# A change to a kernel

A Trainium2 kernel in raw Bass. Each change is traced through the code before it is run; then its result is given, and at the end why.

## The inputs

From the reference program:

~~~python
D_MODEL = 1024
BATCH = 1
SEQ = 512
DEPTH = 2
ATTN_HEADS = 8
HEAD_DIM = 64
ATTN_WIDTH = ATTN_HEADS * HEAD_DIM
DILATED_PATTERNS = ((128, 1), (512, 4), (2048, 16))
REL_BUCKETS = 32
REL_MAX_DISTANCE = 1024
SSD_HEADS = 16
SSD_HEADDIM = 64
SSD_INNER = SSD_HEADS * SSD_HEADDIM
SSD_GROUPS = 2
SSD_STATE = 128
SSD_XBC = SSD_INNER + 2 * SSD_GROUPS * SSD_STATE
SSD_CONV = 7
SSD_CHUNK = 128
SC_WIDTH = 512
SC_CONV = 3
MIX_WIDTH = ATTN_WIDTH + SSD_INNER + SC_WIDTH
N_IN = 3 * ATTN_WIDTH + SSD_INNER + SSD_XBC + 2 * SSD_HEADS + 3 * SC_WIDTH
D_FF = 2816
FFN_CONV = 3
EPS = 1e-6
NEG_INF = -1e30
kernel_name = "hybrid_dilated_ssd_shortconv_encoder"
_drawn_inputs = setup_inputs
def setup_inputs(seed: int = 0) -> dict:
    key = jax.random.key(seed)
    ks = jax.random.split(key, 24)
    nrm = lambda k, shape: jax.random.normal(k, shape, jnp.float32)
    dt0 = jnp.exp(jax.random.uniform(ks[8], (DEPTH, 2, SSD_HEADS), jnp.float32,
                                     math.log(1e-3), math.log(1e-1)))
    return {
        "x": nrm(ks[0], (BATCH, SEQ, D_MODEL)),
        "rel_table": 0.5 * nrm(ks[1], (REL_BUCKETS, ATTN_HEADS)),
        "norm1_g": 1.0 + 0.1 * nrm(ks[2], (DEPTH, D_MODEL)),
        "w_in": nrm(ks[3], (DEPTH, D_MODEL, N_IN)) * D_MODEL ** -0.5,
        "q_norm_g": 1.0 + 0.1 * nrm(ks[4], (DEPTH, HEAD_DIM)),
        "k_norm_g": 1.0 + 0.1 * nrm(ks[5], (DEPTH, HEAD_DIM)),
        "ssd_conv_w": nrm(ks[6], (DEPTH, SSD_CONV, SSD_XBC)) * SSD_CONV ** -0.5,
        "ssd_conv_b": 0.01 * nrm(ks[7], (DEPTH, SSD_XBC)),
        "ssd_dt_bias": dt0 + jnp.log(-jnp.expm1(-dt0)),
        "ssd_a_log": jnp.log(jax.random.uniform(ks[9], (DEPTH, 2, SSD_HEADS), jnp.float32, 1.0, 16.0)),
        "ssd_d": 1.0 + 0.1 * nrm(ks[10], (DEPTH, SSD_HEADS)),
        "ssd_norm_g": 1.0 + 0.1 * nrm(ks[11], (DEPTH, SSD_INNER)),
        "sc_conv_w": nrm(ks[12], (DEPTH, SC_CONV, SC_WIDTH)) * SC_CONV ** -0.5,
        "sc_conv_b": 0.01 * nrm(ks[13], (DEPTH, SC_WIDTH)),
        "w_out": nrm(ks[14], (DEPTH, MIX_WIDTH, D_MODEL)) * MIX_WIDTH ** -0.5,
        "norm2_g": 1.0 + 0.1 * nrm(ks[15], (DEPTH, D_MODEL)),
        "ffn_w_up": nrm(ks[16], (DEPTH, D_MODEL, 2 * D_FF)) * D_MODEL ** -0.5,
        "ffn_conv_w": nrm(ks[17], (DEPTH, FFN_CONV, 2 * D_FF)) * FFN_CONV ** -0.5,
        "ffn_conv_b": 0.01 * nrm(ks[18], (DEPTH, 2 * D_FF)),
        "ffn_w_down": nrm(ks[19], (DEPTH, D_FF, D_MODEL)) * D_FF ** -0.5,
    }
def setup_inputs(seed=0):
    import zlib
    import numpy as np
    out = dict(_drawn_inputs(seed))
    spreads = {}
    factors = {'q_norm_g': 6.744,
     'k_norm_g': 5.996,
     'ssd_conv_b': 3.958,
     'sc_conv_b': 8.0,
     'ffn_conv_b': 6.478}
    for name, (base, spread) in spreads.items():
        noise = np.random.default_rng([zlib.crc32(name.encode()), seed]).standard_normal(out[name].shape)
        drawn = base * np.exp(spread * noise) if base else spread * noise
        out[name] = __import__('jax').numpy.asarray(drawn.astype(out[name].dtype))
    for name, factor in factors.items():
        out[name] = (out[name] * factor).astype(out[name].dtype)
    return out
~~~

## The kernel

This version passes the check below. Parts that the changes do not touch are left out, as marked.

~~~python
import math
from contextlib import ExitStack
import numpy as np
import concourse.bass as bass
from concourse import mybir
F32, F32R = mybir.dt.float32, mybir.dt.float32r
ACT, ALU = mybir.ActivationFunctionType, mybir.AluOpType
P = 128
D_MODEL, SEQ, DEPTH = 1024, 512, 2
HEADS, HEAD_DIM = 8, 64
PATTERNS = ((128, 1), (512, 4), (2048, 16))
BUCKETS, MAX_DISTANCE = 32, 1024
SSD_HEADS, SSD_GROUPS = 16, 2
# ... lines 14 to 20 left out
DOWN_C = -(-FF_T // KT)
# ... lines 22 to 36 left out
PA_N = _at
CONSTS = ("ident", "ones", "le", "ge", "gt", "lt", "headones")
OUT_ORDER = [(m, j) for j in range(2) for m in range(6)] + [(m, j) for m in (6, 7) for j in range(2)]
XBC_ORDER = (8, 9, 10, 11, 0, 1, 2, 3, 4, 5, 6, 7)
CHUNKS = ([("qk", n) for n in range(8)] + [("dt", 0)] + [("v", j) for j in range(4)] + [("xbc", n) for n in XBC_ORDER]
          + [("sc", j) for j in range(12)] + [("z", t) for t in range(8)] + [("o1", m) for m in range(8)]
          + [("o2", m) for m in range(8)] + [("up", j) for j in range(2 * FF_T)] + [("dn", i) for i in range(DOWN_C * KT)])
NCH = len(CHUNKS)
POS = {c: i for i, c in enumerate(CHUNKS)}
SLOTS = CHUNKS[POS["sc", 0]:POS["o2", 0]]
TILES = ([("qk", n) for n in range(8)] + [("dt", 0)] + [("xbc", n) for n in XBC_ORDER] + [("sc", j) for j in range(12)]
         + [("z", t) for t in range(8)] + [("o1", m) for m in range(8)] + [("o2", h) for h in range(16)] + [("up", j) for j in range(2 * FF_T)] + [("down", m) for m in range(KT)])
def _tile_banks():
# ... lines 50 to 56 stand in the diff
        used[last] += 1
    return place, used
TILE_BANK, BANK_USES = _tile_banks()
XBC_BANK7 = sum(TILE_BANK["xbc", n][0] == 7 for n in XBC_ORDER)
UNITS = 4 * HEADS
PAIRS = UNITS // 2
BLOCKS_BEFORE = [11 * (p + 1) // 2 for p in range(PAIRS)]
LAST_PAIR = {n: min(p for p in range(PAIRS) if BLOCKS_BEFORE[p] >= KT * n) for n in range(1, 12)}
def head_of(u):
    return 2 * (u // 8) + u % 2, u % 8 // 2
GROUP_AT = (2, 14)
ROWS_AT = {GROUP_AT[h // 8] + 3 + h % 8: h for h in range(SSD_HEADS)}
PAIR_AT = {GROUP_AT[t // 4] + 5 + 2 * (t % 4): t for t in range(SSD_HEADS // 2)}
NORMS = ("norm1", "ssd0", "ssd1", "norm2")
class Count:
    def __init__(self, handle, per, now):
        self.handle, self.per, self.now = handle, per, now
    def at(self, k):
        return self.handle, self.now[0] * self.per + k
class Steps:
    def __init__(self, eng, sem):
        self.eng, self.sem, self.n = eng, sem, 0
    def __call__(self, ins):
        ins.then_inc(self.sem, 1)
        self.n += 1
        self.eng.wait_ge(self.sem, self.n)
def build_trunk(nc, a):
    ctx = ExitStack()
    now = [0]
    def sb(name, shape, dt=F32):
        return ctx.enter_context(nc.sbuf_tensor(f"sb_{name}", shape, dt))
    def region(name, kb, *parts):
        found = {}
        for n, at, shape, dt in parts:
            assert at * 1024 + 4 * math.prod(shape[1:]) <= kb * 1024, n
            with ExitStack() as st:
                if at:
                    st.enter_context(nc.sbuf_tensor(f"pad_{n}", [P, int(at * 256)], F32))
# ... lines 95 to 97 left out
    def sem(name, per=0):
        return Count(ctx.enter_context(nc.semaphore(name)), per, now)
# ... lines 100 to 150 left out
    XT, SIN, BT, CS, EA, CB, E = (rm[n] for n in ("x_tok", "s_in", "b_tok", "cs", "exp_cs", "cb", "e"))
    HEAD_E = (E[:, 0, :, :], E[:, 1, :, :], SQ[:, :, :])
    SCC, CX, SCA, SCP, Z = (rm[n] for n in ("sc_c", "sc_cx", "sc_acc", "sc_prod", "z"))
# ... lines 154 to 160 left out
    BANK = ctx.enter_context(nc.psum_tensor("banks", [P, 8, SEQ], F32))
    def bank(i):
        return BANK[:, i, :]
    scratch = nc.dram_tensor("bias_rows", [HEADS, COPIES, REL], F32).ap()
    con_landed, setup_landed = sem("con_landed"), sem("setup_landed")
    gains_landed, par_landed = sem("gains_landed"), sem("par_landed")
    x_landed = [sem(f"x_landed{i}") for i in range(4)]
    x_stored = sem("x_stored")
    sel_done, eps_done = sem("sel_done"), sem("eps_done")
    bias_mm, bias_row = sem("bias_mm"), sem("bias_row")
    bias_stored = sem("bias_stored")
    bias_landed = [sem(f"bias_landed{i}", 32) for i in range(4)]
    w_landed = [sem("w_landed0"), sem("w_landed1")]
    w_hi, w_lo, w_used = sem("w_hi", NCH), sem("w_lo", NCH), sem("w_used", NCH)
    evac = {b: sem(f"evac{b}", BANK_USES[b]) for b in BANK_USES}
    dve_step = sem("dve_step")
    sq_done, sq_added, ss_done = sem("sq_done", 16), sem("sq_added", 14), sem("ss_done", 4)
    ln_done, root_done, square_done = sem("ln_done", 4), sem("root_done", 4), sem("square_done", 1)
    n_hi, n_lo = sem("n_hi", 16), sem("n_lo", 16)
    y_sq, y_tree, y_hi, y_lo = sem("y_sq", 8), sem("y_tree", 4), sem("y_hi", 8), sem("y_lo", 8)
    x_part, x_added, o2_first = sem("x_part", 8), sem("x_added", 8), sem("o2_first", 8)
    qk_sq, qk_ss, qk_ln, qk_root, qk_norm = (sem(n, 8) for n in ("qk_sq_done", "qk_ss", "qk_ln", "qk_root", "qk_norm"))
    qk_high, qk_low = sem("qk_high", 8), sem("qk_low", 8)
    dt_row, r_col = sem("dt_row", 1), sem("r_col", 1)
    xbc_scaled, up_scaled, sca_scaled = sem("xbc_scaled", 12), sem("up_scaled", 2 * FF_T), sem("sca_scaled", 4)
    v_copied = sem("v_copied", 4)
    tap_first, tap_done, silu_done = sem("tap_first", 12), sem("tap_done", 12 * 5), sem("silu_done", 3)
    cx_tap, sca_done, sc_hi, sc_lo = sem("cx_tap", 4), sem("sca_done", 8), sem("sc_hi_done", 4), sem("sc_lo_done", 4)
    at_qk, at_neg, at_exp, at_p = (sem(n, UNITS) for n in ("at_qk", "at_neg", "at_exp", "at_p"))
    at_tr, at_ptc = sem("at_tr", UNITS), sem("at_ptc", UNITS)
    at_pv, at_hi, at_lo = sem("at_pv", UNITS), sem("at_hi", 4), sem("at_lo", 4)
    dt_tr, dt_x, dt_e, dt_w, dt_ln, a_exp, dt_done, lndt_done, da_done = (
        sem(n, 1) for n in ("dt_tr", "dt_x", "dt_e", "dt_w", "dt_ln", "a_exp", "dt_done", "lndt_done", "da_done"))
    cs_mm, cs_row, cs_hi, cs_lo, cs_tr, cs_col, dec_mm, dec_exp, ws_done = (
        sem(n, 1) for n in ("cs_mm", "cs_row", "cs_hi_done", "cs_lo_done", "cs_tr", "cs_col", "dec_mm", "dec_exp", "ws_done"))
    tok_tr, tok_copied = sem("tok_tr", 10), sem("tok_copied", 10)
    cb_mm, cb_done, xs_done, st_mm, sin_done = sem("cb_mm", 2), sem("cb_done", 4), sem("xs_done", 12), sem("st_mm", 12), sem("sin_done", 12)
    ab_mm, seg_read, seg_done, e_done, ea_done, g_done, gs_done, y_mm = (
        sem(n, SSD_HEADS) for n in ("ab_mm", "seg_read", "seg_done", "e_done", "ea_done", "g_done", "gs_done", "y_mm"))
    yo_mm, y_read, t_read, z_copied, y_comb = (sem(n, 8) for n in ("yo_mm", "y_read", "t_read", "z_copied", "y_comb"))
    z_done = sem("z_done", 2)
    ff_tap, ff_silu, ff_hi, ff_lo = sem("ff_tap", 2 * FF_T), sem("ff_silu_done", FF_T), sem("ff_hi_done", FF_T), sem("ff_lo_done", FF_T)
    def head_e(h):
        return HEAD_E[h % 8 % 3]
    def par(col, n=1):
        return PAR[:, now[0], col:col + n]
    def column(d, h):
        return d * DIR + h
    def direction_chunk(j):
        d, i = j % 2, j // 2
        return d, (i if d == 0 else QT - 1 - i)
    block = ctx.enter_context(nc.Block())
    @block.sync
    def _(sp):
# ... lines 215 to 229 left out
        for layer in range(DEPTH):
            now[0] = layer
            for pos, (kind, i) in enumerate(CHUNKS):
                if kind == "dt":
                    g = layer * NCH + pos
                    sp.wait_ge(w_lo.handle, g - 1)
                    sp.dma_start(W[:, g % 2, 0:512].rearrange("p (a n) -> p a n", a=2),
                                 a["w_dt"][2 * layer:2 * layer + 2, :, :].rearrange("a p n -> p a n"))\
                        .then_inc(w_landed[g % 2].handle, 16)
                elif kind in ("o1", "o2"):
                    load(pos, a["w_out"], layer * 2 * KT + OUT_ORDER.index((i, int(kind[1]) - 1)))
                elif kind == "up":
                    load(pos, a["w_up"], layer * 2 * FF_T + i)
                elif kind == "dn":
                    last = i % DOWN_C == DOWN_C - 1
                    load(pos, a["w_down"], layer * DOWN_C * KT + i, (FF_T - (DOWN_C - 1) * KT) * P if last else CHUNK)
                else:
                    first = {"qk": C_QK, "v": C_V, "xbc": C_XBC, "z": C_Z, "sc": C_SC}[kind]
                    load(pos, a["w_in"], layer * C_DT + first + i)
                if layer == 0 and (kind, i) == ("qk", 0):
# ... lines 250 to 252 left out
                if layer == 0 and (kind, i) == ("qk", 1):
# ... lines 254 to 257 left out
                if (kind, i) == ("v", 2):
                    if layer == 0:
# ... lines 260 to 263 left out
                for h in range(4, HEADS):
                    if kind == "xbc" and XBC_ORDER.index(i) == 2 + BLOCKS_BEFORE[4 * (h // 2 - 1) - 2] // KT:
# ... lines 266 to 268 left out
        for m in range(KT):
            b, k = TILE_BANK["down", m]
            sp.wait_ge(*evac[b].at(k + 1))
# ... lines 272 to 274 left out
    def _(pool):
# ... lines 276 to 288 left out
        def scale_states(n):
# ... lines 290 to 296 left out
            g.tensor_tensor(SQ[:, j % 2, :].rearrange("p (h e) -> p h e", e=64), XT[:, c, :].rearrange("p (h e) -> p h e", e=64),
                            WS[:, c, col:col + 8].unsqueeze(2).to_broadcast([P, 8, 64]), ALU.mult).then_inc(xs_done.handle, 1)
        def add_directions(h):
            pool.wait_ge(*g_done.at(h + 1))
            g.tensor_tensor(head_e(h)[:, 0, :], head_e(h)[:, 0, :], head_e(h)[:, 1, :], ALU.add).then_inc(gs_done.handle, 1)
        def add_backward(t):
            pool.wait_ge(*y_read.at(t + 1))
            g.tensor_tensor(XC[:, t, 0:SEQ - P], XC[:, t, 0:SEQ - P], T[:, 1, 0:SEQ - P], ALU.add).then_inc(t_read.handle, 1)
        def gate(t):
            pool.wait_ge(*t_read.at(t + 1))
            pool.wait_ge(*z_done.at(t // 4 + 1))
            g.tensor_tensor(XC[:, t, :], XC[:, t, :], Z[:, t % 4, :], ALU.mult).then_inc(y_comb.handle, 1)
        w_low(0)
        w_low(1)
        for layer in range(DEPTH):
            now[0] = layer
            for pos in range(POS["sc", 0]):
                low_after(*CHUNKS[pos])
                if layer == 0 and CHUNKS[pos] == ("qk", 2):
# ... lines 316 to 318 left out
            for s, (kind, i) in enumerate(SLOTS):
# ... lines 320 to 329 left out
                if s in ROWS_AT:
                    add_directions(ROWS_AT[s])
# ... lines 332 to 343 left out
            for m in range(KT):
                low_after("o2", m)
            for j in range(2 * FF_T):
                low_after("up", j)
# ... lines 348 to 354 left out
    def _(act):
        sc = nc.scalar
# ... lines 357 to 372 left out
        def root(name, src, mean_scale):
            n = NORMS.index(name)
# ... lines 375 to 378 left out
            sc.activation(dst, dst, ACT.Exp, scale=-0.5).then_inc(root_done.handle, 1)
        def scan_square(t):
            act.wait_ge(*y_comb.at(t + 1))
            if t >= 4:
                act.wait_ge(*ss_done.at(NORMS.index("ssd0") + 1))
            sc.activation(SQS[:, t % 4, :], XC[:, t, :], ACT.Square).then_inc(y_sq.handle, 1)
        def scan_high(t):
            act.wait_ge(*y_comb.at(t + 1))
            sc.activation(mixed("h", 8 + t), XC[:, t, :], ACT.Copy, scale=par(PA_SNG + t)).then_inc(y_hi.handle, 1)
        def qk_root_of(n):
# ... lines 389 to 392 left out
            sc.activation(QKSQ[:, n, :], QKSQ[:, n, :], ACT.Exp, scale=-0.5).then_inc(qk_root.handle, 1)
# ... lines 394 to 396 left out
        def centre_tap(i):
            n = XBC_ORDER[i]
            b, _ = TILE_BANK["xbc", n]
# ... lines 400 to 402 left out
        def at_soft(u):
# ... lines 404 to 406 left out
            sc.activation(PR[:, u % 4, :], S[:, u % 2, :], ACT.Exp, bias=NEGMAX[:, u % 4:u % 4 + 1], scale=-1.0,
# ... lines 408 to 417 left out
        for layer in range(DEPTH):
            now[0] = layer
            sc.preload_act_table_set("natural_log_exp_and_others")
            if layer == 0:
# ... lines 422 to 432 left out
            for n in range(8):
                b, k = TILE_BANK["qk", n]
                high_after("qk", n)
                act.wait_ge(*evac[b].at(k + 1))
# ... lines 437 to 450 left out
            sc.activation(SM[:, 1, :], SM[:, 1, :], ACT.Exp).then_inc(dt_e.handle, 1)
            sc.activation(par(PA_ALOG, 64), par(PA_ALOG, 64), ACT.Exp).then_inc(a_exp.handle, 1)
# ... lines 453 to 464 left out
            high_after("xbc", XBC_ORDER[0])
            centre_tap(0)
            for p in range(PAIRS):
# ... lines 468 to 470 left out
                for n in range(1, 12):
                    if LAST_PAIR[n] == p - 1:
                        centre_tap(n)
                if p + 1 < PAIRS:
                    at_soft(2 * p + 2)
                    at_soft(2 * p + 3)
                for n in range(1, 12):
                    if LAST_PAIR[n] == p:
                        high_after("xbc", XBC_ORDER[n])
                if p and p % 4 == 0:
                    at_out(p // 4 - 1)
            centre_tap(11)
# ... lines 483 to 488 stand in the diff
                    act.wait_ge(*cs_mm.at(1))
                    sc.activation(T[0:64, 0, :], BANK[0:64, 2, :], ACT.Copy).then_inc(cs_row.handle, 1)
                    sc.activation(CS[0:64, :], BANK[0:64, 2, :], ACT.Copy).then_inc(cs_hi.handle, 1)
                    act.wait_ge(*dec_mm.at(1))
                    sc.activation(EW[:, :, :], bank(4).rearrange("p (c n) -> p c n", n=P), ACT.Exp).then_inc(dec_exp.handle, 1)
                    for b in (0, 1, 7):
                        last = max(k for (kd, _), (bk, k) in TILE_BANK.items() if kd == "xbc" and bk == b)
                        act.wait_ge(*evac[b].at(last + 1))
                    for part in (BC[:, :, :], XC[:, 0:4, :], XC[:, 4:8, :]):
                        sc.activation(part, part, ACT.Silu).then_inc(silu_done.handle, 1)
                    sc.preload_act_table_set("natural_log_exp_and_others")
                if s in GROUP_AT:
                    grp = GROUP_AT.index(s)
                    for n in range(5):
# ... lines 503 to 518 stand in the diff
                    act.wait_ge(*evac[b].at(n + 1))
                    if t:
# ... lines 521 to 543 stand in the diff
                    act.wait_ge(*x_added.at(KT - 1))
                    for k in range(4, KT - 1):
                        norm_high(1, k)
                high_after("o2", m)
                if m == 0:
                    root("ssd1", bank(6), 1.0 * SSD_GROUPS / SSD_W)
                if 1 <= m < KT - 1:
                    act.wait_ge(*x_added.at(m))
                    norm_square(1, m - 1)
                    if m - 1 < 4:
                        norm_high(1, m - 1)
            act.wait_ge(*x_added.at(KT))
            norm_high(1, KT - 1)
            norm_square(1, KT - 2)
            norm_square(1, KT - 1)
            for j in range(2 * FF_T):
                t, col = j // 2, PA_FF + 4 * j
                b, _ = TILE_BANK["up", j]
                high_after("up", j)
# ... lines 563 to 569 left out
                if j % 2 == 1:
                    b, n = TILE_BANK["up", j - 1]
                    act.wait_ge(*evac[b].at(n + 1))
                    if t:
                        act.wait_ge(*ff_hi.at(t))
                    sc.activation(FS[:, :], FG[:, t % 2, :], ACT.Silu).then_inc(ff_silu.handle, 1)
            for i in range(DOWN_C * KT):
                high_after("dn", i)
                if i % DOWN_C == DOWN_C - 1 and layer + 1 < DEPTH:
                    b, n = TILE_BANK["down", i // DOWN_C]
                    act.wait_ge(*evac[b].at(n + 1))
                    now[0] = layer + 1
                    norm_high(0, i // DOWN_C)
                    norm_square(0, i // DOWN_C)
                    now[0] = layer
    @block.vector
    def _(dve):
# ... lines 587 to 590 left out
        def setup():
            dve.wait_ge(con_landed.handle, 16)
            v.tensor_tensor(SEL[:, :], con["ident"][:, 0:64], con["ident"][:, 64:128], ALU.add).then_inc(sel_done.handle, 1)
            for r in range(2):
                dve.wait_ge(bias_mm.handle, r + 1)
                v.tensor_tensor(rm["bias_row"][:, 512 * r:512 * r + 512], BANK[0:HEADS, 4 + r, :],
                                rm["log_count"][:, 512 * r:512 * r + 512], ALU.add).then_inc(bias_row.handle, 1)
            dve.wait_ge(par_landed.handle, 16)
        def norm_low(norm, k):
            dve.wait_ge(*n_hi.at(KT * norm + k + 1))
            v.scalar_tensor_tensor(HLO[:, k, :], X[:, k, :], par((PA_N1, PA_N2)[norm] + k), HHI[:, k, :].bitcast(F32),
                                   ALU.mult, ALU.subtract).then_inc(n_lo.handle, 1)
# ... lines 603 to 612 left out
        def scan_low(t):
            dve.wait_ge(*y_hi.at(t + 1))
            v.scalar_tensor_tensor(mixed("l", 8 + t), XC[:, t, :], par(PA_SNG + t), mixed("h", 8 + t).bitcast(F32),
                                   ALU.mult, ALU.subtract).then_inc(y_lo.handle, 1)
        def root_ready(name):
            dve.wait_ge(*root_done.at(NORMS.index(name) + 1))
        def xbc_scale(i):
            b, _ = TILE_BANK["xbc", XBC_ORDER[i]]
            dve.wait_ge(*w_used.at(POS["xbc", XBC_ORDER[i]] + 1))
            v.tensor_tensor(bank(b), bank(b), RSTD, ALU.mult).then_inc(xbc_scaled.handle, 1)
        def tap(i, m):
            n = XBC_ORDER[i]
            b, _ = TILE_BANK["xbc", n]
# ... lines 626 to 633 left out
            ins = v.scalar_tensor_tensor(acc[:, lo:hi], src[:, lo + o:hi + o], par(PA_CONV7 + 8 * n + t), acc[:, lo:hi],
                                         ALU.mult, ALU.add)
            if m == 5:
                ins.then_inc(evac[b].handle, 1)
            else:
                ins.then_inc(tap_done.handle, 1)
        def qk_scale(n):
            src = (Q, K)[n // 4][:, n % 4, :]
            dve.wait_ge(*qk_root.at(n + 1))
            dve.wait_ge(*evac[TILE_BANK["qk", n][0]].at(TILE_BANK["qk", n][1] + 1))
            v.scalar_tensor_tensor(src, src, par((PA_QG, PA_KG)[n // 4]), QKSQ[:, n, :], ALU.mult, ALU.mult)\
# ... lines 645 to 649 left out
        def at_neg_max(u):
# ... lines 651 to 656 left out
            v.tensor_tensor_reduce(S[:, u % 2, :], bank(2 + u % 2), BIAS[:, h % 4, at:at + SEQ], scale=-1.0, scalar=3e38,
                                   op0=ALU.add, op1=ALU.min, accum_out=NEGMAX[:, u % 4:u % 4 + 1]).then_inc(at_neg.handle, 1)
        def at_normalize(u):
            dve.wait_ge(*at_exp.at(u + 1))
            col = slice(u % 4, u % 4 + 1)
            step(v.reciprocal(RDEN[:, col], DEN[:, col]))
            v.tensor_scalar(PR[:, u % 4, :], PR[:, u % 4, :], RDEN[:, col], None, ALU.mult).then_inc(at_p.handle, 1)
        def at_low(t):
            dve.wait_ge(*at_hi.at(t + 1))
            v.tensor_tensor(rm["ml_at"][:, t, :], bank(6), rm["mh_at"][:, t, :].bitcast(F32), ALU.subtract).then_inc(at_lo.handle, 1)
        def chunks(x):
            return x.rearrange("p (c l) -> p c l", l=P)
        def seg(h):
            grp, n = h // 8, h % 8
            dve.wait_ge(*ab_mm.at(h + 1))
            if n >= 3:
                dve.wait_ge(*y_mm.at(8 * grp + 2 * ((n - 3) // 2) + 2))
            elif grp:
                dve.wait_ge(*y_mm.at(8))
            if n % 3 == 2:
                dve.wait_ge(*st_mm.at(6 * grp + 6))
            columns = AS[:, :, h:h + DIR + 1:DIR].rearrange("p c d -> p d c").unsqueeze(3).to_broadcast([P, 2, QT, P])
            v.tensor_tensor(head_e(h).rearrange("p d (c l) -> p d c l", l=P),
                            BANK[:, 2:4, :].rearrange("p d (c l) -> p d c l", l=P), columns, ALU.subtract).then_inc(seg_read.handle, 1)
            dve.wait_ge(*seg_read.at(h + 1))
            v.tensor_scalar(head_e(h), head_e(h), 80.0, None, ALU.min).then_inc(seg_done.handle, 1)
        def weigh(h):
            dve.wait_ge(*e_done.at(h + 1))
            v.tensor_tensor(head_e(h), head_e(h), CB[:, :, :], ALU.mult).then_inc(g_done.handle, 1)
        def combine(t):
            dve.wait_ge(*y_mm.at(2 * t + 2))
            step(v.scalar_tensor_tensor(XC[:, t, :], XC[:, t, :], par(PA_D + t), bank(6 + t % 2), ALU.mult, ALU.add))
            dve.wait_ge(*yo_mm.at(t + 1))
            dve.wait_ge(*ea_done.at(2 * t + 2))
            spans = (slice(P, SEQ), slice(0, SEQ - P))
            if t:
                dve.wait_ge(*t_read.at(t))
            for d in range(2):
                step(v.tensor_tensor(T[:, d, spans[d]], BANK[:, 4 + d, spans[d]], EA[:, t % 2, d, :], ALU.mult))
            v.tensor_tensor(XC[:, t, spans[0]], XC[:, t, spans[0]], T[:, 0, spans[0]], ALU.add).then_inc(y_read.handle, 1)
        def mask_products(grp):
            dve.wait_ge(*cb_mm.at(grp + 1))
            for d in range(2):
                v.tensor_tensor(chunks(CB[:, d, :]), chunks(bank(6)), con[("le", "ge")[d]].unsqueeze(1).to_broadcast([P, QT, P]),
                                ALU.mult).then_inc(cb_done.handle, 1)
        def state_in(n):
# ... lines 703 to 712 left out
            step(v.tensor_tensor(T[:, d, :].rearrange("p (h e) -> p h e", e=64), SIN[:, d, i - 1, :].rearrange("p (h e) -> p h e", e=64),
                                 EW[:, c, col:col + 8].unsqueeze(2).to_broadcast([P, 8, 64]), ALU.mult))
            dve.wait_ge(*st_mm.at(n + 1))
            v.tensor_tensor(SIN[:, d, i, :], bank(4 + d), T[:, d, :], ALU.add).then_inc(sin_done.handle, 1)
        for layer in range(DEPTH):
            now[0] = layer
            if layer == 0:
# ... lines 720 to 726 left out
            for n in range(8):
                b, _ = TILE_BANK["qk", n]
                dve.wait_ge(*w_used.at(POS["qk", n] + 1))
                v.tensor_tensor((Q, K)[n // 4][:, n % 4, :], bank(b), RSTD, ALU.mult).then_inc(evac[b].handle, 1)
                if n == 0:
                    v.tensor_tensor(RSTD2, RSTD, RSTD, ALU.mult).then_inc(square_done.handle, 1)
                    v.tensor_copy(T[64:128, 0, :], RS[64:128, 0, :]).then_inc(dt_row.handle, 1)
                if n == 0 and layer == 0:
# ... lines 735 to 739 left out
            b, _ = TILE_BANK["dt", 0]
            dve.wait_ge(*w_used.at(POS["dt", 0] + 1))
            v.tensor_tensor(T[0:64, 0, :], BANK[0:64, b, :], RS[0:64, 0, :], ALU.mult).then_inc(evac[b].handle, 1)
# ... lines 743 to 764 left out
            step(v.tensor_tensor(SM[:, 3, :], SM[:, 3, :], SM[:, 0, :], ALU.mult))
            step(v.tensor_tensor(SM[:, 3, :], SM[:, 3, :], SM[:, 1, :], ALU.mult))
# ... lines 767 to 769 left out
            v.scalar_tensor_tensor(DA[:, :, :], DT[:, :, :], -1.0, par(PA_ALOG, 64).unsqueeze(1).to_broadcast([P, QT, 64]),
                                   ALU.mult, ALU.mult).then_inc(da_done.handle, 1)
# ... lines 772 to 791 left out
            for s, (kind, i) in enumerate(SLOTS):
                if s == 0:
                    at_low(3)
                    dve.wait_ge(*cs_hi.at(1))
                    v.tensor_tensor(CS[64:128, :], BANK[0:64, 2, :], CS[0:64, :].bitcast(F32), ALU.subtract).then_inc(cs_lo.handle, 1)
                    dve.wait_ge(*dec_exp.at(1))
                    v.tensor_tensor(WS[:, :, :], EW[:, :, 0:64], DT[:, :, :], ALU.mult).then_inc(ws_done.handle, 1)
                if s == 1:
                    dve.wait_ge(*cs_tr.at(1))
                    dve.wait_ge(*lndt_done.at(1))
                    step(v.tensor_tensor(AS[:, :, :].rearrange("p c n -> p (c n)"), BANK[:, 3, 0:256], SM[:, 2, :], ALU.subtract))
                    dve.sem_inc(cs_col.handle, 1)
                if s in ROWS_AT:
                    seg(ROWS_AT[s])
# ... lines 806 to 811 left out
                b, n = TILE_BANK[kind, i]
                if kind == "sc" and i % 3 == 0:
# ... lines 814 to 816 left out
                    v.tensor_tensor(SCC[:, :], bank(b), RSTD2, ALU.mult).then_inc(evac[b].handle, 1)
                if kind == "sc" and i % 3 == 1:
                    b0, n0 = TILE_BANK[kind, i - 1]
                    dve.wait_ge(*w_used.at(POS[kind, i] + 1))
                    dve.wait_ge(*evac[b0].at(n0 + 1))
                    v.tensor_tensor(CX[:, :], bank(b), SCC[:, :], ALU.mult).then_inc(evac[b].handle, 1)
                if kind == "sc" and i % 3 == 2:
# ... lines 824 to 827 left out
                    v.tensor_tensor(bank(b), bank(b), RSTD, ALU.mult).then_inc(sca_scaled.handle, 1)
                    dve.wait_ge(*sca_scaled.at(t + 1))
                    v.tensor_tensor(SCP[:, :], bank(b), SCA[:, :], ALU.mult).then_inc(evac[b].handle, 1)
                    dve.wait_ge(*evac[b].at(n + 1))
                    v.tensor_copy(rm["mh_sc"][:, t, :], SCP[:, :]).then_inc(sc_hi.handle, 1)
                if kind == "o1":
                    dve.wait_ge(*w_used.at(POS[kind, i] + 1))
                    v.tensor_tensor(X[:, i, :], bank(b), X[:, i, :], ALU.add).then_inc(evac[b].handle, 1)
                if s in ROWS_AT:
                    weigh(ROWS_AT[s])
                if s in PAIR_AT:
                    combine(PAIR_AT[s])
                if kind == "sc" and i % 3 == 1:
                    t = i // 3
                    dve.wait_ge(*cx_tap.at(t + 1))
                    for tp, o in ((0, -1), (2, 1)):
                        lo, hi = max(0, -o), SEQ - max(0, o)
                        v.scalar_tensor_tensor(SCA[:, lo:hi], CX[:, lo + o:hi + o], par(PA_SC + 4 * t + tp), SCA[:, lo:hi],
                                               ALU.mult, ALU.add).then_inc(sca_done.handle, 1)
                        dve.wait_ge(*sca_done.at(2 * t + 1 + tp // 2))
                if kind == "z":
                    dve.wait_ge(*w_used.at(POS[kind, i] + 1))
                    if i < 4:
                        dve.wait_ge(*sc_lo.at(4))
                    else:
                        dve.wait_ge(*y_comb.at(i - 3))
# ... lines 854 to 861 stand in the diff
                dve.wait_ge(*evac[b1].at(n1 + 1))
                for half in range(2):
                    b, n = TILE_BANK["o2", 2 * m + half]
                    root_ready(f"ssd{half}")
                    dve.wait_ge(*(o2_first.at(m + 1) if half == 0 else w_used.at(POS["o2", m] + 1)))
                    if m:
                        dve.wait_ge(*(x_part.at(m) if half == 0 else x_added.at(m)))
                    v.tensor_tensor(T[:, half, :], bank(b), (RSTD2, rm['rstd_ssd1'][:, :])[half], ALU.mult).then_inc(evac[b].handle, 1)
                    dve.wait_ge(*evac[b].at(n + 1))
                    if half:
                        dve.wait_ge(*x_part.at(m + 1))
                    v.tensor_tensor(X[:, m, :], X[:, m, :], T[:, half, :], ALU.add).then_inc((x_part, x_added)[half].handle, 1)
                    if m == KT - 1 and half == 0:
# ... lines 875 to 884 left out
            for j in range(2 * FF_T):
                t, col = j // 2, PA_FF + 4 * j
                b, n = TILE_BANK["up", j]
                acc = (FG, FV)[j % 2][:, t % 2, :]
                dve.wait_ge(*w_used.at(POS["up", j] + 1))
                v.tensor_tensor(bank(b), bank(b), RSTD, ALU.mult).then_inc(up_scaled.handle, 1)
                dve.wait_ge(*ff_tap.at(j + 1))
                step(v.scalar_tensor_tensor(acc[:, 1:SEQ], BANK[:, b, 0:SEQ - 1], par(col), acc[:, 1:SEQ], ALU.mult, ALU.add))
                v.scalar_tensor_tensor(acc[:, 0:SEQ - 1], BANK[:, b, 1:SEQ], par(col + 2), acc[:, 0:SEQ - 1], ALU.mult, ALU.add)\
                    .then_inc(evac[b].handle, 1)
                if j % 2 == 1:
                    dve.wait_ge(*evac[b].at(n + 1))
# ... lines 897 to 899 left out
                    step(v.tensor_tensor(FP[:, :], FS[:, :], acc, ALU.mult))
                    v.tensor_copy(FHI[:, t, :], FP[:, :]).then_inc(ff_hi.handle, 1)
            for m in range(KT):
                b, n = TILE_BANK["down", m]
                dve.wait_ge(*w_used.at(POS["dn", DOWN_C * m + DOWN_C - 1] + 1))
                v.tensor_tensor(X[:, m, :], bank(b), X[:, m, :], ALU.add).then_inc(evac[b].handle, 1)
                if layer + 1 < DEPTH:
                    now[0] = layer + 1
# ... lines 908 to 910 left out
                    now[0] = layer
    @block.tensor
    def _(pe):
        mm, transpose = nc.tensor.matmul, nc.tensor.transpose
        def bias_rows():
            pe.wait_ge(setup_landed.handle, 48)
            for r in range(2):
                mm(BANK[0:HEADS, 4 + r, :], rm["table"][:, :], rm["onehot"][:, 512 * r:512 * r + 512], start=True, stop=True)\
# ... lines 919 to 923 left out
        def tile_bank(kind, i):
            b, k = TILE_BANK[kind, i]
            if now[0] or k:
                pe.wait_ge(*evac[b].at(k))
# ... lines 928 to 931 left out
        def block_of(kind, i, k, width=P):
            s = weights(kind, i) if k == 0 else (now[0] * NCH + POS[kind, i]) % 2
            b = tile_bank(kind, i) if k == 0 else TILE_BANK[kind, i][0]
            at = slice(width * k, width * k + P)
# ... lines 936 to 938 left out
        def tile(kind, i, width=P, head=None):
# ... lines 940 to 946 left out
        def scan_sum(grp):
            pe.wait_ge(*y_tree.at(2 * grp + 2))
            if grp == 0:
                pe.wait_ge(*y_read.at(7))
            else:
                pe.wait_ge(*root_done.at(NORMS.index("ssd0") + 1))
            mm(bank(6), con["ones"], SQS[:, 0, :], start=True, stop=True).then_inc(ss_done.handle, 1)
        def qk_sum(n):
            b, k = TILE_BANK["qk", n]
# ... lines 956 to 961 left out
        def values(j):
            s = weights("v", j)
            for c in range(QT):
                at = slice(P * c, P * c + P)
                for k in range(2):
                    cols = slice(512 * k, 512 * k + 512)
# ... lines 968 to 970 left out
        def qk_pair(p):
            if p:
                pe.wait_ge(*at_neg.at(2 * p))
            for n, (qs, ks) in enumerate(((QHI, KHI), (QLO, KHI), (QHI, KLO))):
                for u in (2 * p, 2 * p + 1):
                    h, qt = head_of(u)
                    hs = slice(64 * (h % 2), 64 * (h % 2) + 64)
# ... lines 978 to 980 left out
        def turn(u):
# ... lines 982 to 984 left out
            for j in range(QT):
                ins = transpose(BANK[:, 4 + u % 2, P * j:P * j + P], PR[:, u % 4, P * j:P * j + P], con["ident"])
            ins.then_inc(at_tr.handle, 1)
        def pv(p):
# ... lines 989 to 992 left out
            for j in range(QT):
                for u in (2 * p, 2 * p + 1):
                    h, half = 2 * t + u % 2, 64 * (u % 2)
                    ins = mm(BANK[half:half + 64, 6, P * qt:P * qt + P], V[:, j, 64 * h:64 * h + 64], PTS[:, u % 4, j, :],
# ... lines 997 to 999 left out
        def cumulate():
            pe.wait_ge(*da_done.at(1))
            pe.wait_ge(*at_neg.at(UNITS))
            for c in range(QT):
                for d in range(2):
                    ins = mm(BANK[DIR * d:DIR * d + DIR, 2, P * c:P * c + P], DA[:, c, DIR * d:DIR * d + DIR],
                             con[("le", "ge")[d]], start=True, stop=True)
            ins.then_inc(cs_mm.handle, 1)
            pe.wait_ge(*at_ptc.at(UNITS))
            for c in range(QT):
                for d in range(2):
                    mm(BANK[:, 4, P * c + DIR * d:P * c + DIR * d + DIR], con[("gt", "lt")[d]],
                       DA[:, c, DIR * d:DIR * d + DIR], start=True, stop=True)
                ins = mm(BANK[:, 4, P * c + 64:P * c + P], con["ones"], DA[:, c, :], start=True, stop=True)
            ins.then_inc(dec_mm.handle, 1)
        def to_tokens(grp):
            pe.wait_ge(*silu_done.at(2 + grp))
            if grp:
                pe.wait_ge(*y_read.at(4))
                pe.wait_ge(*ea_done.at(8))
                pe.wait_ge(*seg_done.at(8))
            else:
                pe.wait_ge(*cs_lo.at(1))
                pe.wait_ge(*cs_row.at(1))
                pe.wait_ge(*dec_exp.at(1))
                pe.wait_ge(*at_lo.at(4))
                pe.wait_ge(*evac[7].at(XBC_BANK7))
            for c in range(QT):
                ins = transpose(BANK[:, 2, P * c:P * c + P], BC[:, grp, P * c:P * c + P], con["ident"])
            ins.then_inc(tok_tr.handle, 1)
            for c in range(QT):
                for m in range(4):
                    ins = transpose(BANK[:, 4 + c, P * m:P * m + P], XC[:, 4 * grp + m, P * c:P * c + P], con["ident"])
                ins.then_inc(tok_tr.handle, 1)
        def chunk_products(grp):
            pe.wait_ge(*tok_copied.at(5 * grp + 5))
            for c in range(QT):
                at = slice(P * c, P * c + P)
                ins = mm(BANK[:, 6, at], BC[:, grp, at], BC[:, 2 + grp, at], start=True, stop=True)
            ins.then_inc(cb_mm.handle, 1)
        def chunk_state(n):
            grp, j = n // 6, n % 6
            d, c = direction_chunk(j)
            pe.wait_ge(*xs_done.at(n + 1))
            if j >= 2:
                pe.wait_ge(*sin_done.at(n - 1))
            mm(bank(4 + d), BT[:, c, :], SQ[:, j % 2, :], start=True, stop=True).then_inc(st_mm.handle, 1)
# ... lines 1047 to 1053 stand in the diff
            if h % 8 == 0:
                pe.wait_ge(*tok_copied.at(5 * (h // 8) + 1))
            if h == 0:
                pe.wait_ge(sel_done.handle, 1)
            for d in range(2):
                ins = mm(bank(2 + d), SEL[:, column(d, h):column(d, h) + 1].to_broadcast([P, P]), CS[:, :], start=True, stop=True)
            ins.then_inc(ab_mm.handle, 1)
        def within(t):
            pe.wait_ge(*gs_done.at(2 * t + 2))
            if t % 4 == 0:
                pe.wait_ge(*cb_done.at(2 * (t // 4) + 2))
            if t >= 2:
                pe.wait_ge(*y_read.at(t - 1))
            for c in range(QT):
                for h in (2 * t, 2 * t + 1):
                    half = 64 * (h % 2)
                    ins = mm(BANK[half:half + 64, 6 + t % 2, P * c:P * c + P], XT[:, c, 64 * (h % 8):64 * (h % 8) + 64],
                             head_e(h)[:, 0, P * c:P * c + P], start=True, stop=True)
                    if c == QT - 1:
                        ins.then_inc(y_mm.handle, 1)
        def from_states(t):
            grp, at = t // 4, slice(P * (t % 4), P * (t % 4) + P)
            pe.wait_ge(*sin_done.at(6 * grp + 6))
            if t:
                pe.wait_ge(*y_read.at(t))
            for i in range(QT - 1):
                for d in range(2):
                    c = i + 1 if d == 0 else QT - 2 - i
                    ins = mm(BANK[:, 4 + d, P * c:P * c + P], SIN[:, d, i, at], BC[:, 2 + grp, P * c:P * c + P],
                             start=True, stop=True)
            ins.then_inc(yo_mm.handle, 1)
        def output_first(m, head):
            s, b = weights("o1", m), tile_bank("o1", m)
            for k in range(KT):
                if k == KT // 2 and head is not None:
                    row_sums(head)
                at = slice(P * k, P * k + P)
                ins = products(bank(b), WHI[:, s, at], WLO[:, s, at], mixed("h", k), mixed("l", k), k == 0, k == KT - 1)
            ins.then_inc(w_used.handle, 1)
        def output_scan(m):
            s = weights("o2", m)
            for grp in range(SSD_GROUPS):
                b = tile_bank("o2", 2 * m + grp)
                for k in range(4):
                    if m == 0:
                        pe.wait_ge(*y_lo.at(4 * grp + k + 1))
                    at = slice(P * (4 * grp + k), P * (4 * grp + k) + P)
                    ins = products(bank(b), WHI[:, s, at], WLO[:, s, at], mixed("h", 8 + 4 * grp + k), mixed("l", 8 + 4 * grp + k),
                                   k == 0, k == 3)
                ins.then_inc((o2_first, w_used)[grp].handle, 1)
        for layer in range(DEPTH):
            now[0] = layer
            for n in range(8):
                for k in range(KT):
# ... lines 1108 to 1114 stand in the diff
                if n == 1 and layer == 0:
                    bias_rows()
                if n >= 1:
                    qk_sum(n - 1)
            tile("dt", 0, 64)
            qk_sum(7)
            values(0)
            b, n = TILE_BANK["dt", 0]
            pe.wait_ge(*evac[b].at(n + 1))
            pe.wait_ge(*dt_row.at(1))
            pe.wait_ge(*qk_ln.at(7))
            for c in range(QT):
                ins = transpose(BANK[:, 6, P * c:P * c + P], T[:, 0, P * c:P * c + P], con["ident"])
# ... lines 1128 to 1131 left out
            for k in range(KT):
                block_of("xbc", XBC_ORDER[0], k)
# ... lines 1134 to 1140 left out
            for p in range(PAIRS):
                if p + 1 < PAIRS:
                    qk_pair(p + 1)
                for upto in (BLOCKS_BEFORE[p] - 2, BLOCKS_BEFORE[p]):
                    while done < upto:
                        block_of("xbc", XBC_ORDER[1 + done // KT], done % KT)
# ... lines 1147 to 1151 left out
            for s, (kind, i) in enumerate(SLOTS):
                if kind == "o1":
                    output_first(i, ROWS_AT.get(s))
                else:
                    tile(kind, i, head=ROWS_AT.get(s))
# ... lines 1157 to 1159 left out
                if s == 1:
                    pe.wait_ge(*cs_row.at(1))
                    for c in range(QT):
                        ins = transpose(BANK[:, 3, 64 * c:64 * c + 64], T[0:64, 0, P * c:P * c + P], con["ident"][0:64, 0:64])
# ... lines 1164 to 1177 left out
            pe.wait_ge(*y_read.at(8))
# ... lines 1179 to 1182 left out
            for j in range(2 * FF_T):
                for k in range(KT):
                    if j == 0:
                        pe.wait_ge(*n_lo.at(KT + k + 1))
                    block_of("up", j, k)
                    if (j, k) == (1, 3):
                        norm_sum(1)
            for m in range(KT):
                b = tile_bank("down", m)
                for j in range(DOWN_C):
# ... lines 1193 to 1195 left out
                    for k in range(n):
                        at = slice(P * k, P * k + P)
# ... lines 1198 to 1227 left out
def kernel(x, rel_table, norm1_g, w_in, q_norm_g, k_norm_g, ssd_conv_w, ssd_conv_b, ssd_dt_bias, ssd_a_log, ssd_d,
# ... lines 1229 to 1236 left out
    sc = np.stack([_blocks(m, KT) for m in (wc, wxin, wb)], axis=2).reshape(DEPTH, 12, P, CHUNK)
    win = np.concatenate([_blocks(wx, KT), _blocks(wq, KT), _blocks(wk, KT), v_chunks, _blocks(wz, KT), sc], axis=1)
    def padded(m):
        m = m.reshape(m.shape[:-1] + (2, SSD_HEADS))
        m = np.concatenate([m, np.zeros(m.shape[:-1] + (DIR - SSD_HEADS,), m.dtype)], axis=-1)
        return m.reshape(m.shape[:-2] + (2 * DIR,))
    wd = padded(wdt).reshape(DEPTH, 2, 4, P, 64).transpose(0, 1, 3, 2, 4).reshape(DEPTH * 2, P, 256)
    up = np.stack(np.split(_blocks(f(ffn_w_up), KT), 2, axis=1), axis=2)
# ... lines 1245 to 1252 left out
    params = np.concatenate([p.reshape(DEPTH, P, -1) for p in (
        columns(f(norm1_g)[:, None]), columns(f(norm2_g)[:, None]),
        np.concatenate([f(q_norm_g)] * 2, axis=1)[:, :, None], np.concatenate([f(k_norm_g)] * 2, axis=1)[:, :, None],
        conv7, columns(np.repeat(f(ssd_d), SSD_W // SSD_HEADS, axis=1)[:, None]), columns(f(ssd_norm_g)[:, None]),
# ... lines 1257 to 1263 left out
    arrays = {
# ... lines 1265 to 1268 left out
        "w_up": up.reshape(-1, P, CHUNK),
# ... lines 1270 to 1278 left out
~~~

## The check

Each version is built for the chip and then run in the instruction-level simulator with its race detector on. The run must end, and the outputs must be finite and agree with the reference within bounds. A version can fail by a data race, a semaphore race, a deadlock, NaN or inf, wrong values, a read of memory that it has not written, or a refusal by the build. The simulator fills memory that was never written with NaN and refuses most reads of bytes that still belong to an earlier tile.

## Change 1, to the kernel above

~~~diff
--- before.py
+++ after.py
@@ -50,7 +50,7 @@
     place, used, last = {}, {0: 0, 1: 0, 7: 0}, 1
     for kind, i in TILES:
         if kind in ("xbc", "o2", "up"):
-            last = (1, 7, 0)[(XBC_ORDER.index(i) if kind == "xbc" else i) % 3]
+            last = (1, 7, 0)[{"xbc": XBC_ORDER.index(i) if kind == "xbc" else 0, "o2": i, "up": i + 1}[kind] % 3]
         else:
             last = 1 - last % 7
         place[kind, i] = last, used[last]
@@ -483,6 +483,22 @@
             at_evac(UNITS - 2)
             at_evac(UNITS - 1)
             for s, (kind, i) in enumerate(SLOTS):
+                if s in ROWS_AT:
+                    h = ROWS_AT[s]
+                    half = slice(64 * (h % 2), 64 * (h % 2) + 64)
+                    act.wait_ge(*seg_read.at(h + 1))
+                    if h >= 4:
+                        act.wait_ge(*y_read.at(h // 2 - 1))
+                    sc.activation(EA[half, (h // 2) % 2, :, :].rearrange("p d l -> p (d l)"),
+                                  BANK[half, 2:4, :].rearrange("p b s -> p (b s)")[:, P:P + 768], ACT.Exp).then_inc(ea_done.handle, 1)
+                    act.wait_ge(*seg_done.at(h + 1))
+                    sc.activation(head_e(h), head_e(h), ACT.Exp).then_inc(e_done.handle, 1)
+                if s and SLOTS[s - 1] in (("z", 3), ("z", 7)):
+                    for last in (SLOTS[s - 1][1] - 1, SLOTS[s - 1][1]):
+                        b, n = TILE_BANK["z", last]
+                        act.wait_ge(*evac[b].at(n + 1))
+                    sc.activation(Z[:, :, :], Z[:, :, :], ACT.Silu).then_inc(z_done.handle, 1)
+                    sc.preload_act_table_set("natural_log_exp_and_others")
                 high_after(kind, i)
                 if s == 0:
                     at_out(3)
@@ -503,16 +519,6 @@
                         act.wait_ge(*tok_tr.at(5 * grp + n + 1))
                         dst = BT[:, :, :].rearrange("p c n -> p (c n)") if n == 0 else XT[:, n - 1, :]
                         sc.activation(dst, bank((2, 4, 5, 6, 7)[n]), ACT.Copy).then_inc(tok_copied.handle, 1)
-                if s in ROWS_AT:
-                    h = ROWS_AT[s]
-                    half = slice(64 * (h % 2), 64 * (h % 2) + 64)
-                    act.wait_ge(*seg_read.at(h + 1))
-                    if h >= 4:
-                        act.wait_ge(*y_read.at(h // 2 - 1))
-                    sc.activation(EA[half, (h // 2) % 2, :, :].rearrange("p d l -> p (d l)"),
-                                  BANK[half, 2:4, :].rearrange("p b s -> p (b s)")[:, P:P + 768], ACT.Exp).then_inc(ea_done.handle, 1)
-                    act.wait_ge(*seg_done.at(h + 1))
-                    sc.activation(head_e(h), head_e(h), ACT.Exp).then_inc(e_done.handle, 1)
                 if kind == "sc" and i % 3 == 1:
                     t = i // 3
                     b, n = TILE_BANK[kind, i]
@@ -521,23 +527,19 @@
                         act.wait_ge(*sc_hi.at(t))
                     sc.activation(SCA[:, :], CX[:, :], ACT.Identity, bias=par(PA_SC + 4 * t + 3), scale=par(PA_SC + 4 * t + 1))\
                         .then_inc(cx_tap.handle, 1)
-                if kind == "z" and i % 4 == 3:
-                    for last in (i - 1, i):
-                        b, n = TILE_BANK[kind, last]
-                        act.wait_ge(*evac[b].at(n + 1))
-                    sc.activation(Z[:, :, :], Z[:, :, :], ACT.Silu).then_inc(z_done.handle, 1)
-                    sc.preload_act_table_set("natural_log_exp_and_others")
                 if 20 <= s < 24:
                     scan_square(s - 20)
                     scan_high(s - 20)
+                if s == 25:
+                    act.wait_ge(*y_read.at(8))
+                    for t in range(4, 7):
+                        scan_high(t)
                 if s == 26:
+                    scan_high(7)
                     root("ssd0", bank(6), 1.0 * SSD_GROUPS / SSD_W)
                     for t in range(4, 7):
                         scan_square(t)
             scan_square(7)
-            act.wait_ge(*y_read.at(8))
-            for t in range(4, 8):
-                scan_high(t)
             for m in range(KT):
                 if m == KT - 1:
                     act.wait_ge(*o2_first.at(KT))
@@ -854,8 +856,9 @@
                     v.tensor_tensor(Z[:, i % 4, :], bank(b), RSTD, ALU.mult).then_inc(evac[b].handle, 1)
                 if 20 <= s < 24:
                     scan_low(s - 20)
-            for t in range(4, 8):
-                scan_low(t)
+                if s == 25:
+                    for t in range(4, 8):
+                        scan_low(t)
             dve.wait_ge(*t_read.at(8))
             for m in range(KT):
                 b1, n1 = TILE_BANK["o1", m]
@@ -1047,7 +1050,7 @@
         def row_sums(h):
             if h:
                 pe.wait_ge(*ea_done.at(h))
-                pe.wait_ge(*seg_done.at(h))
+                pe.wait_ge(*seg_read.at(h))
             else:
                 pe.wait_ge(*cs_lo.at(1))
                 pe.wait_ge(*cs_col.at(1))
@@ -1108,7 +1111,7 @@
                     if n == 0:
                         pe.wait_ge(*n_lo.at(k + 1))
                     block_of("qk", n, k)
-                    if (n, k) == (1, 1):
+                    if (n, k) == (1, 1 if layer else 3):
                         if layer == 0:
                             pe.wait_ge(con_landed.handle, 16)
                         norm_sum(0)
~~~

### Trace

1. The hunks, in order.
 - `_tile_banks`: `up` tiles take `(1, 7, 0)[(i + 1) % 3]`; `xbc` and `o2` keep their rule. Touches banks 0, 1, 7, `TILE_BANK`, `BANK_USES`, `evac`.
 - ACT slot loop, top: the head block (`seg_read`, `y_read`, `EA`, `ea_done`, `seg_done`, `head_e`, `e_done`) and the `Z` Silu (`z_done`) now precede `high_after(kind, i)`. The Silu is keyed on the previous slot.
 - ACT: the old head block is removed.
 - ACT: the old Silu is removed. `scan_high(4..6)` moves to s == 25 behind `y_read(8)`, `scan_high(7)` to s == 26.
 - DVE: `scan_low(4..7)` moves to the end of s == 25.
 - PE `row_sums`: `seg_done.at(h)` becomes `seg_read.at(h)`.
 - PE qk: `norm_sum(0)` comes after block (1, 3) in layer 0, still (1, 1) in layer 1.

2. Constants. `SLOTS` has sc at s 0-11, z at 12-19, o1 at 20-27. `ROWS_AT`: heads 0-7 at 5-12, heads 8-15 at 17-24. `PAIR_AT`: pairs 0-3 at 7, 9, 11, 13; pairs 4-7 at 19, 21, 23, 25.

3. Banks. From `last = 1`, qk0 is on 0 and dt on 0. xbc runs 1, 7, 0 and ends on 0 (index 11), so `XBC_BANK7` stays 4. sc0, z0 and o1 0 are on 1; o1 7 is on 0. o2 15 has 15 % 3 = 0, bank 1. Before, up 0 also took bank 1. Now up 0 is on 7, up 1 on 0, up 2 on 1. Their previous users are o2 13, o2 14 and o2 15, whose `evac` increments the DVE issues in that order. `tile_bank` waits `evac[b].at(k)` with k from the same table.

4. Tail: up 43 has 44 % 3 = 2, bank 0. down 0 takes `1 - 0 % 7` = 1 and down 7 takes 0. Next layer's qk 0 on bank 0 waits for all of this layer's uses through `now[0] * per`. Do readers hard-code a bank? The visible ones use `TILE_BANK["up", j]`. The bank of `norm_sum(1)` is in left-out lines; banks 0, 1 and 7 were all already in use by `up` tiles around it. Is a half-finished bank reused? Neighbours up j and j+1 still differ. Closed.

5. `row_sums(h)` writes banks 2 and 3. Readers of the previous contents are `seg(h-1)`'s first instruction, ending in `seg_read`, and the `EA` activation, ending in `ea_done`. The second `seg` instruction, `v.tensor_scalar(head_e(h), head_e(h), 80.0, ...)`, touches SBUF only. Both PSUM readers are still awaited: `ea_done.at(h)` and `seg_read.at(h)`. For h = 8, banks 2 and 4-7 are also used by `to_tokens(1)`, which keeps `seg_done.at(8)`, and `row_sums(8)` waits `tok_copied.at(6)`. Does `head_e` reuse rely on the dropped wait? `seg(h)` waits `y_mm` itself, which follows `gs_done`, `g_done`, `e_done`, `seg_done`. Closed.

6. Head block before `high_after`: can ACT wait on something that needs this slot's weights? First trip, s = 5, h = 0: `seg_read.at(1)` needs `ab_mm.at(1)`, issued inside the slot's own tile. Its weights follow the two-slot alternation `g % 2`, so they are the product of s = 3. The DVE puts `seg` at the top of its slot. At h = 4 (s = 9), `y_read.at(1)` is combine(0) at DVE s = 7. At h = 12 (s = 21), `y_read.at(5)` is combine(4) at s = 19. At h = 14 (s = 23), `y_read.at(6)` is combine(5) at s = 21. All earlier.

7. Does `seg` wait on something later? h = 3 (s = 8) needs `y_mm.at(2)`, pair 0, which combine(0) at s = 7 already needed. h = 11 (s = 20) needs `y_mm.at(10)`, pair 4, needed by combine(4) at s = 19. h = 2 (s = 7) and h = 10 (s = 19) need `st_mm.at(6)` and `at(12)`. The slots of `chunk_state` and of Pool's `scale_states` are left out. If a scaling that feeds them stood behind Pool's `low_after` of the same slot, the new order could close a cycle; nothing printed shows that. combine(0) in DVE slot 7 needs `yo_mm.at(1)`, hence `sin_done.at(6)`, so the states belong around or before slot 7.

8. Silu. After ("z", 3) it runs at the top of s = 16, after ("z", 7) at s = 20 behind head 11's block. Waits are on evac of z2/z3 (banks 1, 0) and z6/z7, the same as before. DVE z4 at s = 16 waits `y_comb.at(1)`, which needs `z_done` 1; ACT reaches it needing only DVE s = 15. At s = 20 head 11 needs DVE past s = 19, whose z7 needs `y_comb.at(4)`, and that needs only `z_done` 1. So gate(4), waiting for `z_done` 2, is not needed by head 11. `row_sums(11)` needs `ea_done.at(11)` from ACT s = 19. No cycle. The following `preload_act_table_set` still precedes the next Exp.

9. DVE s = 25 now blocks on `y_hi.at(8)`. Chain: scan_high(7) sits at ACT s = 26 after `high_after("o1", 6)`. That can wait for PE's o1 6, on bank 1, whose `tile_bank` waits evac of o1 4 (DVE s = 24). Weights for o1 6 come from o1 4's slot. So PE needs nothing past DVE s = 25. combine(7) stands earlier in that same DVE slot, so `y_read.at(8)` is available to ACT at s = 25.

10. `y_comb.at(8)` comes from Pool's gate(7), needing `t_read.at(8)`, from `add_backward(7)`, from combine(7). The Pool slot of gate(7) is left out. In slot 25 or 26 it is reachable, since `high_after` of both precedes ACT's waits. Only behind `low_after("o1", 7)` would it cycle. combine(7)'s slot, 25, points to the former but does not prove it.

11. Data for the moved `scan_high(4..6)`. Each still waits `y_comb.at(t + 1)`, so `XC` is final. Destinations `mixed("h", 12..14)` share a region behind `y_read.at(8)`. Formerly ACT had also passed `y_comb.at(8)` through scan_square(7), and all o1 tiles. Could Pool's last reads of `T` and `Z`, or PE's o1 reads, alias them? combine(7) awaited `y_mm.at(16)` and `yo_mm.at(8)`, so `XT`, `SIN`, `BC` and `head_e` are finished with. The layout of `mixed` is left out; the visible explicit wait covers the scan buffers. `scan_low` follows `y_hi`, so it inherits that order, and counts of `y_hi` and `y_lo` stay in t order.

12. root("ssd0") at s = 26 needs `scan_sum(0)`: `y_tree.at(2)` and `y_read.at(7)` (combine(6), s = 23). The first squares are at ACT s 20-23. No dependence on DVE beyond s = 25. scan_square(4) keeps its `ss_done` wait.

13. `norm_sum(0)` two blocks later in layer 0: blocks (1, 2) and (1, 3) need only weights of qk 1 and the normalized X already awaited at n = 0. qk_sum(0) still follows at the end of n = 1, and `con_landed` is still awaited before the sum. Closed.

14. Weighing: banks, `row_sums` and the norm sum close on printed lines. The riskiest new access is `scan_high(4..6)` at s = 25, ordered by `act.wait_ge(*y_read.at(8))` and its `y_comb` wait. The residual risk is the unseen Pool slot of gate(7) and the aliasing of `mixed`. No printed line shows a cycle or race, so a pass is forecast.

Verdict before the run: it passes the check (chance of passing: 82 in 100).

### Result

The version passed the check. It also gave the right result on a Trainium2 chip.

## Why change 1 passed

A near version produced NaN or inf:

~~~text
NonfiniteError: dt.float32@sb_e_set:[[2048, 128], [1, 1024]]_acted has 158 nonfinite elements, 0.12054443359375%
~~~

From that version to this one (the hunks that bear on the fault; 3 others are left out):

~~~diff
--- before.py
+++ after.py
@@ -489,9 +488,10 @@
                     half = slice(64 * (h % 2), 64 * (h % 2) + 64)
                     act.wait_ge(*seg_read.at(h + 1))
-                    sc.activation(head_e(h), head_e(h), ACT.Exp).then_inc(e_done.handle, 1)
                     if h >= 4:
                         act.wait_ge(*y_read.at(h // 2 - 1))
                     sc.activation(EA[half, (h // 2) % 2, :, :].rearrange("p d l -> p (d l)"),
                                   BANK[half, 2:4, :].rearrange("p b s -> p (b s)")[:, P:P + 768], ACT.Exp).then_inc(ea_done.handle, 1)
+                    act.wait_ge(*seg_done.at(h + 1))
+                    sc.activation(head_e(h), head_e(h), ACT.Exp).then_inc(e_done.handle, 1)
                 if s and SLOTS[s - 1] in (("z", 3), ("z", 7)):
                     for last in (SLOTS[s - 1][1] - 1, SLOTS[s - 1][1]):
@@ -681,7 +681,9 @@
             v.tensor_tensor(head_e(h).rearrange("p d (c l) -> p d c l", l=P),
                             BANK[:, 2:4, :].rearrange("p d (c l) -> p d c l", l=P), columns, ALU.subtract).then_inc(seg_read.handle, 1)
+            dve.wait_ge(*seg_read.at(h + 1))
+            v.tensor_scalar(head_e(h), head_e(h), 80.0, None, ALU.min).then_inc(seg_done.handle, 1)
         def weigh(h):
             dve.wait_ge(*e_done.at(h + 1))
-            v.scalar_tensor_tensor(head_e(h), head_e(h), EXP_MAX, CB[:, :, :], ALU.min, ALU.mult).then_inc(g_done.handle, 1)
+            v.tensor_tensor(head_e(h), head_e(h), CB[:, :, :], ALU.mult).then_inc(g_done.handle, 1)
         def combine(t):
             dve.wait_ge(*y_mm.at(2 * t + 2))
~~~

The moved ACT block still runs `act.wait_ge(*seg_done.at(h + 1))` before `sc.activation(head_e(h), head_e(h), ACT.Exp)`. `seg_done` is raised by `v.tensor_scalar(head_e(h), head_e(h), 80.0, None, ALU.min)`, so Exp reads arguments of at most 80 and its result, about 5.5e34, fits fp32. The change relaxes only `row_sums`, which writes banks 2 and 3. Their readers, the `seg` subtraction and the `EA` activation, are awaited through `seg_read` and `ea_done`, and the clamp touches SBUF only. The token copy out of bank 2 before head 8 is awaited through `tok_copied`.

The near version applied Exp right after `seg_read`, unclamped, and bounded afterwards with `ALU.min` against `EXP_MAX`. The message names `sb_e_set` and `_acted`, with 1024 elements per partition, the size of one `head_e` of 2 x 512. 158 of 128 x 1024 elements is 0.1205%, as printed. Likely these are large positive differences at positions that the `le`/`ge` masks in `CB` zero. The later `min` could make them finite, but the check had already seen Exp's output.

The deciding rule comes from the check's text and the message: a non-finite result of an activation fails, even if a later instruction would bound it. The near version on a chip: not run.

The trace in hindsight. The forecast was right. Step 5 decided the relaxed wait: it named both readers of banks 2 and 3 and found the clamp "touches SBUF only". Step 5 also listed `seg_done` ahead of `e_done`, but no step asked what the 80.0 clamp does to Exp's range, which is what the near version breaks. Step 4 rested on the left-out `norm_sum` bank, steps 6 and 9 on the left-out weight helpers, step 7 on the slots of `chunk_state` and `scale_states`, step 10 on gate(7)'s Pool slot, step 11 on the layout of `mixed`, and step 12 on the left-out places where `y_tree` is raised and `scan_sum(0)` is issued. The pass settles for the simulator that none of these deadlocks or races in this version; the chip run shows only a right result.

To carry over. When a change moves an Exp or relaxes waits around it, check that the clamp on its input still completes before it, because this check rejects an inf in an intermediate even where a later `min` and mask would remove it. For a relaxed wait before a PSUM overwrite, list every reader of those banks and match each to a wait that remains.
